# A change to a kernel

A Trainium2 kernel in Tile. Each change is traced through the code before it is run; then its result is given, and at the end why.

## The inputs

From the reference program:

~~~python
D_MODEL = 1024
BATCH = 1
SEQ = 512
DEPTH = 2
HEAD_DIM = 64
CHUNK = 64
FOX_HEADS = 4
FOX_BLOCK = 128
GLA_HEADS = 4
GLA_LOWRANK = 16
GLA_TAU = 16.0
RET_HEADS = 4
ROPE_THETA = 10000.0
SSD_HEADS = 8
SSD_GROUPS = 2
SSD_STATE = 64
SSD_CONV = 4
SSD_INNER = SSD_HEADS * HEAD_DIM
SSD_CONV_CH = SSD_INNER + 2 * SSD_GROUPS * SSD_STATE
FOX_W = FOX_HEADS * HEAD_DIM
GLA_W = GLA_HEADS * HEAD_DIM
RET_W = RET_HEADS * HEAD_DIM
N_BRANCH = 4
FFN_HIDDEN = ((8 * D_MODEL + 3 * 256 - 1) // (3 * 256)) * 256
NORM_EPS = 1e-6
IN_SPLITS = (FOX_W, FOX_W, FOX_W, FOX_HEADS,
             GLA_W, GLA_W, GLA_W, GLA_LOWRANK, GLA_W,
             RET_W, RET_W, RET_W, RET_W,
             SSD_INNER, SSD_CONV_CH, SSD_HEADS,
             N_BRANCH * D_MODEL)
N_IN = sum(IN_SPLITS)
kernel_name = 'hybrid_fox_gla_ret_ssd_trunk'
~~~

The reference program's inputs, by name, type and shape:

~~~text
x: float32 [1, 512, 1024]
positions: int32 [1, 512]
ln1: float32 [2, 1024]
ln2: float32 [2, 1024]
w_in: float32 [2, 1024, 8220]
fox_bf: float32 [2, 4]
fox_qn: float32 [2, 64]
fox_kn: float32 [2, 64]
gla_w2: float32 [2, 16, 256]
gla_b: float32 [2, 256]
gla_norm: float32 [2, 64]
ret_norm: float32 [2, 64]
ssd_conv_w: float32 [2, 4, 768]
ssd_conv_b: float32 [2, 768]
ssd_dt_bias: float32 [2, 8]
ssd_a_log: float32 [2, 8]
ssd_d: float32 [2, 8]
ssd_norm: float32 [2, 512]
w_up_a: float32 [2, 256, 1024]
w_up_b: float32 [2, 256, 1024]
w_up_c: float32 [2, 256, 1024]
w_up_d: float32 [2, 512, 1024]
w_out: float32 [2, 1024, 1024]
w_ffn_in: float32 [2, 1024, 5632]
w_ffn_out: float32 [2, 2816, 1024]
~~~

## The kernel

This version passes the check below. Parts that the changes do not touch are left out, as marked.

~~~python
import math
from contextlib import ExitStack
import numpy as np
import concourse.bass as bass
import concourse.tile as tile
from concourse import mybir
from concourse._compat import with_exitstack
F32 = mybir.dt.float32
F32R = mybir.dt.float32r
I32 = mybir.dt.int32
AF = mybir.ActivationFunctionType
ALU = mybir.AluOpType
AX = mybir.AxisListType
PSUM = bass.MemoryType.PSUM
P = 128
S = 512
D = 1024
KD = D // P
NB = S // P
FFN = 2816
NF = FFN // P
DEPTH = 2
NH = 4
EPS = 1e-6
BIG = -3.0e38
C_FQ, C_FK, C_FV, C_FF = 0, 256, 512, 768
C_GQ, C_GK, C_GV, C_GLR, C_GR = 772, 1028, 1284, 1540, 1556
C_RQ, C_RK, C_RV, C_RG = 1812, 2068, 2324, 2580
C_Z, C_X, C_DT, C_G = 2836, 3348, 4116, 4124
SLAB = 8
AHEAD = 2
WARM = 10
TILE = 5.2
LAG = 1
PACE = (4.5, 5.0, 5.0, 7.5)
WIDE = 256 + 28
PARTS = (6, 6, 6, 4)
PLAIN = 2
FRONT = 26 * 8 + 24 + 2 * 16 + 32 * 8 + 80 + 64 + 2 * PLAIN * KD
BLOCKS = FRONT + NF * KD
TOKEN = (10, 11, 12, 25, 26, 41, 42)
SLABS = DEPTH * BLOCKS // SLAB
HK = KD // 2
H = S // 2
QUADS = DEPTH * (NF - PLAIN) // 2 * 4
LOGG = np.log(1.0 - 2.0 ** (-5.0 - np.arange(NH, dtype=np.float64)))
def _const_parts():
    i = np.arange(P)
    same = (i[:, None] // 64) == (i[None, :] // 64)
# ... lines 50 to 62 left out
        for half in range(2):
# ... lines 64 to 67 left out
    one = np.ones((P, 1))
# ... lines 69 to 92 left out
def _layout(parts):
    off, at = {}, 0
    for n, w in parts:
        off[n] = (at, w)
        at += w
    return off, at
EXACT_OFF, EXACT_N = _layout([(n, a.shape[1]) for n, a in _const_parts()[0]])
CONST_OFF, CONST_N = _layout([(n, a.shape[1]) for n, a in _const_parts()[1]])
PAR_OFF, PAR_N = _layout([
# ... lines 102 to 104 left out
def _bits8(v):
    m, e = math.frexp(v)
    return math.ldexp(math.floor(m * 256) / 256, e)
def _two_pi_parts():
    r, out = 2 * math.pi, []
    for _ in range(3):
        c = _bits8(r)
        out.append(c)
        r -= c
    return out + [float(np.float32(r))]
@with_exitstack
def trunk(ctx: ExitStack, tc: tile.TileContext, keys, qkeys, xin, pos, wst, wsq, par, ext, cst, out):
    nc = tc.nc
    V, A, G, T = nc.vector, nc.scalar, nc.gpsimd, nc.tensor
    cp = ctx.enter_context(tc.tile_pool(name="cp", bufs=1))
    gap = [ctx.enter_context(tc.tile_pool(name="gap0", bufs=1))]
    wp = ctx.enter_context(tc.tile_pool(name="wp", bufs=3))
    gap.append(ctx.enter_context(tc.tile_pool(name="gap1", bufs=1)))
    bp = ctx.enter_context(tc.tile_pool(name="bp", bufs=1))
    np_ = ctx.enter_context(tc.tile_pool(name="np", bufs=4))
    sp = ctx.enter_context(tc.tile_pool(name="sp", bufs=3))
    pm = ctx.enter_context(tc.tile_pool(name="pm", bufs=4, space=PSUM))
    px = ctx.enter_context(tc.tile_pool(name="px", bufs=4, space=PSUM))
    uid = [0]
    def nm(s):
        uid[0] += 1
        return f"{s}{uid[0]}"
    def pad(pool, n):
        pool.tile([P, n // 4], F32, tag=nm("pad"), name=nm("pad"))
    def piece(tag, shift=0):
        t = wp.tile([P, SLAB * P + 64], F32R, tag=tag, name=nm(tag))
        return t[:, shift:shift + SLAB * P]
    pools = {}
    def phase(**bufs):
        if not pools:
            for g, n in zip(gap, (32, 256)):
                if n:
                    pad(g, n)
        st = ExitStack()
        pad(st.enter_context(tc.tile_pool(name=nm("gap"), bufs=1)), 128 if "fp" in bufs else 64)
        for n, b in bufs.items():
            pools[n] = st.enter_context(tc.tile_pool(name=nm(n), bufs=b, reuse_waits="tile"))
        return st
    def mixers():
        return phase(gp=2, vp=2, bd=1, tp=33)
    def TT(dtype=F32):
        return pools["tp"].tile([P, S], dtype, tag="t", name=nm("t"))
    def NT(dtype=F32):
        return np_.tile([P, S], dtype, tag="n", name=nm("n"))
    def FT(shape, dtype=F32):
        return pools["fp"].tile(shape, dtype, tag="f", name=nm("f"))
    def MM():
        return pm.tile([P, S], F32, tag="mm", name=nm("mm"))
    def MX():
        return px.tile([P, S], F32, tag="mx", name=nm("mx"))
    def SM(shape, tag, bufs=None):
        return sp.tile(shape, F32, tag=tag, name=nm(tag), bufs=bufs)
    def chunked(ap, n=NB):
        return ap.rearrange("p (c t) -> p c t", c=n)
    def mm(o, l, r, start, stop):
        T.matmul(o, lhsT=l, rhs=r, start=start, stop=stop, skip_group_check=True)
    def mm3(o, l, r, start, stop):
        (lh, ll), (rh, rl) = l, r
        mm(o, lh, rh, start, False)
        mm(o, lh, rl, False, False)
        mm(o, ll, rh, False, stop)
    def mm2(o, l, r, start, stop):
        pairs = [(a, r) for a in l] if isinstance(l, tuple) else [(l, b) for b in r]
        for i, (a, b) in enumerate(pairs):
            mm(o, a, b, start and i == 0, stop and i == 1)
    def split(src, hi, lo):
        seen["copy"] = A.copy(out=hi, in_=src)
        V.tensor_tensor(out=lo, in0=src, in1=hi.bitcast(F32), op=ALU.subtract)
        return hi, lo
    def split_tile(t):
        return split(t, TT(F32R), TT(F32R))
    def split_small(t, shape, tag):
        return split(t, sp.tile(shape, F32R, tag=tag + "h", name=nm(tag), bufs=1), sp.tile(shape, F32R, tag=tag + "l", name=nm(tag), bufs=1))
    seen = {"set": None, "last": None}
    def order(a, b):
        tc.add_manual_dep(a.ins, b.ins.name, mybir.DependencyInfo(mybir.DependencyClass.NoSync, mybir.DependencyReason.DATA), reason="table")
    def act(out, in_, func, **kw):
        want = {AF.Ln: "natural_log_exp_and_others", AF.Exp: "natural_log_exp_and_others", AF.Silu: "silu_and_others", AF.Sin: "silu_and_others", AF.Sigmoid: "sigmoid_and_others"}.get(func)
        pre = None
        if want and want != seen["set"]:
            pre = A.preload_act_table_set(want)
            if seen["last"] is not None:
                order(pre, seen["last"])
            seen["set"] = want
            seen["pre"] = pre
        i = A.activation(out=out, in_=in_, func=func, **kw)
        if want:
            order(i, seen["pre"])
            seen["last"] = i
        return i
    raw, ready = [], []
    cap = [SLABS]
    def load():
        n = len(raw)
        if n < SLABS:
            t = wp.tile([P, SLAB * P], F32, tag="wr", name=nm("wr"), bufs=2)
            for h in halves(n):
                nc.sync.dma_start(out=t[:, h], in_=wst[n][:, h])
            raw.append(t)
    def halves(n):
        cuts = (0, 4, 8) if n == 0 else (0, 8)
        return [slice(a * P, b * P) for a, b in zip(cuts, cuts[1:])]
    def convert():
        n = len(ready)
        if n < SLABS:
            far = n % (BLOCKS // SLAB) in TOKEN
            hi, lo = (piece("wh", 16), piece("wl", 48)) if far else (piece("wh"), piece("wl"))
            for h in halves(n):
                split(raw[n][:, h], hi[:, h], lo[:, h])
            ready.append((hi, lo))
            raw[n] = None
    def ahead(n):
        while len(ready) < min(SLABS, cap[0], n):
            if len(raw) == len(ready):
                load()
            convert()
    def block(*key, width=1):
        n = len(keys)
        if n % SLAB == 0:
            ahead(n // SLAB + AHEAD)
            if n // SLAB:
                ready[n // SLAB - 1] = None
        for i in range(width):
            keys.append(key[:-1] + (key[-1] + i * P,))
        i = n % SLAB
        hi, lo = ready[n // SLAB]
        sl = slice(i * P, (i + width) * P)
        return hi[:, sl], lo[:, sl]
    def wide(l, k):
        if k % 3 == 0:
            n = len(keys)
            assert n % SLAB == 0
            ahead(n // SLAB + AHEAD)
            keys.extend([("wide", l, k, 0)] * SLAB)
        hi, lo = ready[len(keys) // SLAB - 1]
        assert (len(keys) // SLAB - 1) % (BLOCKS // SLAB) in TOKEN
        sl = slice((k % 3) * WIDE, (k % 3 + 1) * WIDE)
        return hi[:, sl], lo[:, sl]
    scope = mixers()
    x = cp.tile([P, KD, S], F32, name="x")
    pr = cp.tile([P, DEPTH, PAR_N], F32, name="pr")
# ... lines 251 to 263 left out
    cs = cp.tile([P, CONST_N], F32, name="cs")
    cr = cp.tile([P, EXACT_N], F32R, name="cr")
    posi = []
    def fetch(out, in_):
        order(nc.sync.dma_start(out=out, in_=in_), behind)
    def constants():
        fetch(pr[:, 0, w:], par[:, 0, w:])
        for o in range(0, EXACT_N, S):
            n = min(S, EXACT_N - o)
            t = TT()
            fetch(t[:, :n], ext[:, o:o + n])
            G.tensor_copy(out=cr[:, o:o + n], in_=t[:, :n])
        fetch(cs, cst)
        posi.append(TT(I32))
        fetch(posi[0], pos)
        fetch(pr[:, 1:], par[:, 1:])
# ... lines 280 to 285 left out
    def C(n):
        o, w = CONST_OFF[n]
        return cs[:, o:o + w]
    def R(n):
        o, w = EXACT_OFF[n]
        return cr[:, o:o + w]
# ... lines 292 to 300 left out
    eps, one, hpi = C("eps"), C("one"), C("hpi")
    cosT = cp.tile([P, S], F32, name="cosT")
    sinT = cp.tile([P, S], F32, name="sinT")
    def rotary():
        ang = TT()
        V.tensor_copy(out=ang, in_=posi.pop())
        V.tensor_scalar(out=ang, in0=ang, scalar1=C("inv"), scalar2=None, op0=ALU.mult)
        n = TT()
        V.tensor_scalar(out=n, in0=ang, scalar1=1.0 / (2 * math.pi), scalar2=12582912.0, op0=ALU.mult, op1=ALU.add)
        V.tensor_scalar(out=n, in0=n, scalar1=-12582912.0, scalar2=None, op0=ALU.add)
        for c in _two_pi_parts():
            V.scalar_tensor_tensor(out=ang, in0=n, scalar=-c, in1=ang, op0=ALU.mult, op1=ALU.add)
        V.tensor_scalar(out=ang, in0=ang, scalar1=3.1415925, scalar2=-3.1415925, op0=ALU.min, op1=ALU.max)
# ... lines 314 to 316 left out
    def newton(r, total, width, a=None):
        a = TT() if a is None else a
        V.scalar_tensor_tensor(out=a, in0=total, scalar=width * EPS, in1=r, op0=ALU.add, op1=ALU.mult)
        V.scalar_tensor_tensor(out=a, in0=a, scalar=-0.5 / width, in1=r, op0=ALU.mult, op1=ALU.mult)
        V.scalar_tensor_tensor(out=r, in0=a, scalar=1.5, in1=r, op0=ALU.add, op1=ALU.mult)
    def rstd_of(total, width):
        r = NT()
        act(out=r, in_=total, func=AF.Ln, scale=1.0 / width, bias=eps)
        act(out=r, in_=r, func=AF.Exp, scale=-0.5)
        newton(r, total, width, NT())
        return r
    class Norm:
        def __init__(self, gain, shift=0):
            self.gain = gain
            self.hi, self.lo = (self.room(t, shift) for t in ("xh", "xl"))
            self.part = []
        def room(self, tag, shift):
            t = bp.tile([P, KD * S + P // 2], F32R, tag=tag, name=nm(tag))
            return t[:, shift:shift + KD * S].rearrange("p (k s) -> p k s", k=KD)
        def __getitem__(self, k):
            return self.hi[:, k], self.lo[:, k]
        def feed(self, k, squares=True):
            g = self.gain[:, k:k + 1]
            act(out=self.hi[:, k], in_=x[:, k], func=AF.Copy, scale=g)
            V.scalar_tensor_tensor(out=self.lo[:, k], in0=x[:, k], scalar=g, in1=self.hi[:, k].bitcast(F32), op0=ALU.mult, op1=ALU.subtract)
            if squares:
                self.square(k)
# ... lines 344 to 357 left out
        def rstd(self):
            ps = MM()
            mm2(ps, ones, split(self.sum, NT(F32R), NT(F32R)), True, True)
            self.r = rstd_of(ps, D)
        def turn(self):
            self.rt = SM([P, NB], "rt", 1)
            t = TT()
            V.tensor_tensor(out=chunked(t), in0=chunked(self.r), in1=ident.unsqueeze(1).broadcast_to([P, NB, P]), op=ALU.mult)
            V.tensor_reduce(out=self.rt, in_=chunked(t), axis=AX.X, op=ALU.add)
    def group(name, l, cols, src, nk, hook=None):
        ps = [MX() for _ in cols]
        for k in range(nk):
            if hook and k == 4:
                hook()
            for i, c in enumerate(cols):
                mm3(ps[i], block(name, l, k, c), src[k], k == 0, k == nk - 1)
        return ps
    def proj(name, l, c, src, nk):
        ps = MM()
        for k in range(nk):
            mm3(ps, block(name, l, k, c), src[k], k == 0, k == nk - 1)
        return ps
    def layer(l, n1, scope):
        sbd = pools["bd"].tile([P, 7, 2, P], F32, name=nm("sbd"))
        G.memset(sbd, 0.0)
        gp, vp = pools["gp"], pools["vp"]
        cap[0] = len(keys) // SLAB + FRONT // SLAB
        def PR(n):
            o, w = PAR_OFF[n]
            return pr[:, l, o:o + w]
        fill = []
        owed = [0.0]
        def pull(us):
            owed[0] += us
            while owed[0] > 0 and fill:
                cost, f = fill.pop(0)
                f()
                owed[0] -= cost
        def drain(gen, us):
            for want in gen:
                pull(us * (1 if want is None else want))
        def mix(a, b):
            n = max(len(a), len(b))
            return [t for i in range(n) for l_ in (a, b) for t in l_[i:i + 1]]
# ... lines 402 to 404 left out
        def conv(i, src):
            c = TT()
            V.tensor_scalar(out=c, in0=src, scalar1=cw[:, 18 + i:19 + i], scalar2=cb[:, i:i + 1], op0=ALU.mult, op1=ALU.add)
            for d in (1, 2, 3):
                kk = 3 - d
                V.scalar_tensor_tensor(out=c[:, d:], in0=src[:, :S - d], scalar=cw[:, kk * 6 + i:kk * 6 + i + 1], in1=c[:, d:], op0=ALU.mult, op1=ALU.add)
            act(out=c, in_=c, func=AF.Silu)
            xs[i] = c
        def scaled(ps, scale=None):
            t = TT()
            if scale is None:
                V.tensor_tensor(out=t, in0=ps, in1=n1.r, op=ALU.mult)
            else:
                V.scalar_tensor_tensor(out=t, in0=ps, scalar=scale, in1=n1.r, op0=ALU.mult, op1=ALU.mult)
            return t
        def first():
            for k in range(KD):
                n1.square(k, seen["copy"])
            constants()
# ... lines 424 to 434 left out
        def keep(dst, i, c, scale=None):
            def go():
                dst[i] = scaled(proj("w_in", l, c, n1, KD), scale)
            return TILE, go
        def tokmajor(dst, c, stacked=False):
            st = {}
            def go(half):
                def f():
                    if half == 0:
                        if not stacked:
                            dst.append(vp.tile([P, NB, 256], F32, tag="v", name=nm("v")))
# ... lines 446 to 469 left out
        gv = [vp.tile([P, NB, 256], F32, tag="v", name=nm("v"))]
# ... lines 471 to 478 left out
        for tb in range(NB):
# ... lines 480 to 484 left out
        V.tensor_tensor(out=v12, in0=v12, in1=sg, op=ALU.mult)
# ... lines 486 to 489 left out
        V.tensor_scalar(out=z12, in0=e12, scalar1=2.0, scalar2=None, op0=ALU.add)
        V.reciprocal(out=z12, in_=z12)
        V.tensor_tensor(out=z12, in0=z12, in1=e12, op=ALU.mult)
        V.tensor_tensor(out=e12, in0=z12, in1=z12, op=ALU.mult)
        acc = SM([P, NB, 12], "acc12", 1)
        V.tensor_scalar(out=acc, in0=e12, scalar1=2.0 / 17, scalar2=None, op0=ALU.mult)
        for d in (15, 13, 11, 9, 7, 5, 3):
            V.scalar_tensor_tensor(out=acc, in0=acc, scalar=2.0 / d, in1=e12, op0=ALU.add, op1=ALU.mult)
        V.scalar_tensor_tensor(out=acc, in0=acc, scalar=2.0, in1=z12, op0=ALU.add, op1=ALU.mult)
        s12 = SM([P, NB, 12], "s12", 1)
        V.scalar_tensor_tensor(out=s12, in0=v12, scalar=0.0, in1=acc, op0=ALU.max, op1=ALU.add)
        lf = SM([P, NB, 4], "lf", 1)
        V.tensor_scalar(out=lf, in0=s12[:, :, :4], scalar1=-1.0, scalar2=None, op0=ALU.mult)
        dt = s12[:, :, 4:]
        ea = SM([P, 8], "ea", 1)
        act(out=ea, in_=PR("alog"), func=AF.Exp)
        dta = SM([P, NB, 8], "dta", 1)
        V.scalar_tensor_tensor(out=dta, in0=dt, scalar=-1.0, in1=ea.unsqueeze(1).broadcast_to([P, NB, 8]), op0=ALU.mult, op1=ALU.mult)
        glrT = sp.tile([96, S], F32R, tag="glrT", name=nm("glrT"), bufs=1)
        G.memset(glrT.bitcast(F32), 1.0)
        w2 = sp.tile([96, 256], F32R, tag="w2", name=nm("w2"), bufs=1)
        A.copy(out=w2, in_=PR("w2")[:96])
        V.tensor_tensor(out=w2[64:], in0=PR("w2")[64:96], in1=w2[64:].bitcast(F32), op=ALU.subtract)
        ps = MX()
        for tb in range(NB):
            T.transpose(ps[:16, tb * P:(tb + 1) * P], glr[:, tb], ident)
        A.copy(out=glrT[:16], in_=ps[:16])
        V.tensor_tensor(out=glrT[32:48], in0=ps[:16], in1=glrT[:16].bitcast(F32), op=ALU.subtract)
        A.copy(out=glrT[64:80], in_=ps[:16])
        lfp = SM([P, NB, 4], "lfp", 1)
        V.memset(lfp[:, 0], 0.0)
        for tb in range(1, NB):
            V.tensor_tensor(out=lfp[:, tb], in0=lfp[:, tb - 1], in1=lf[:, tb - 1], op=ALU.add)
        dts = split_small(dta, [P, NB, 8], "dts")
        def stacked_rows(ps, n, blocks, low=None):
            t, r = TT(), TT(F32R)
            if n < 32:
                V.memset(t[:32], 0.0)
            V.tensor_tensor(out=chunked(t[:n]), in0=ps[:n, :P].unsqueeze(1).broadcast_to([n, NB, P]), in1=C(blocks)[:n].unsqueeze(2).broadcast_to([n, NB, P]), op=ALU.mult)
            if low is None:
                G.memset(r[64:].bitcast(F32), 0.0)
            else:
                G.tensor_copy(out=chunked(r[64:]), in_=C(low)[64:].unsqueeze(2).broadcast_to([64, NB, P]))
            A.copy(out=r[:32], in_=t[:32])
            V.tensor_tensor(out=r[32:64], in0=t[:32], in1=r[:32].bitcast(F32), op=ALU.subtract)
            return r
        def headnorm(pos_, gain, gates_, res):
            sq = []
            for po in pos_:
                t = TT()
                act(out=t, in_=po, func=AF.Square)
                sq.append(split_tile(t))
            yield
            pn, r = [], []
            for q in sq:
                ps = MX()
                mm2(ps, bones, q, True, True)
                pn.append(ps)
            yield
            for ps in pn:
                t = TT()
                act(out=t, in_=ps, func=AF.Ln, scale=1.0 / 64, bias=eps)
                r.append(t)
            for j, t in enumerate(r):
                act(out=t, in_=t, func=AF.Exp, scale=-0.5)
                newton(t, pn[j], 64)
                V.scalar_tensor_tensor(out=t, in0=pos_[j], scalar=gain, in1=t, op0=ALU.mult, op1=ALU.mult)
                V.tensor_tensor(out=t, in0=t, in1=gates_[j], op=ALU.mult)
                res[j] = split_tile(t)
        yd = [None] * 4
        def ssd():
            Bt, Ct = xs[4], xs[5]
            pw = MX()
            dflat = tuple(t.rearrange("p c h -> p (c h)") for t in dts)
            mm2(pw[:, :32], lst, dflat, True, True)
            mm2(pw[:, 32:64], ones, dflat, True, True)
            wend = SM([P, NB, 8], "wend", 1)
            act(out=wend.rearrange("p c h -> p (c h)"), in_=pw[:, :32], func=AF.Exp)
# ... lines 568 to 573 left out
            for c in range(NB):
                ts = slice(c * P, (c + 1) * P)
                for g in range(2):
                    gs = slice(64 * g, 64 * g + 64)
                    mm(pcb[g][:, ts], Bt[gs, ts], Ct[gs, ts], True, True)
            for ps in pcb:
                t = TT()
                V.tensor_tensor(out=chunked(t), in0=chunked(ps), in1=Uf.unsqueeze(1).broadcast_to([P, NB, P]), op=ALU.mult)
                cbm.append(t)
            yield
            ps = MX()
            for c in range(NB):
                T.transpose(ps[:, c * P:(c + 1) * P], Bt[:, c * P:(c + 1) * P], ident)
            btok = TT()
            A.copy(out=btok, in_=ps)
            ps = MX()
            mm(ps[:32, :P], dta.rearrange("p c h -> p (c h)"), Uf, True, True)
            rows = stacked_rows(ps, 32, "blk8")
            heads = stacked_rows(ps, 32, "blkc", "blkc")
            ch, cl = (sp.tile([32, P], F32R, tag=n, name=nm(n), bufs=1) for n in ("csh", "csl"))
            split(ps[:32, :P], ch, cl)
            pick = [TT(F32R), TT(F32R)]
            for n, t in enumerate(pick):
                part = selc[:, 4 * n:4 * n + 4]
                G.tensor_copy(out=chunked(t[:64]), in_=part[:64].bitcast(F32).unsqueeze(2).broadcast_to([64, NB, P]))
                for e, a, b in ((V, 64, ch), (G, 96, cl)):
                    e.tensor_tensor(out=chunked(t[a:a + 32]), in0=part[:32].bitcast(F32).unsqueeze(2).broadcast_to([32, NB, P]), in1=b.bitcast(F32).unsqueeze(1).broadcast_to([32, NB, P]), op=ALU.mult)
            sel = TT(F32R)
            G.tensor_copy(out=sel.rearrange("p (r g n) -> p r g n", r=4, g=2), in_=sel8.unsqueeze(3).broadcast_to([P, 4, 2, 64]))
            xdt, xdw = [], []
            for c in range(NB):
                ps = MX()
                for i in range(4):
                    T.transpose(ps[:, i * P:(i + 1) * P], xs[i][:, c * P:(c + 1) * P], ident)
                t = TT()
                V.tensor_tensor(out=chunked(t, 8), in0=chunked(ps, 8), in1=dt[:, c].unsqueeze(2).broadcast_to([P, 8, 64]), op=ALU.mult)
                xdt.append(t)
                if c < NB - 1:
                    w = TT()
                    G.tensor_tensor(out=chunked(w, 8), in0=chunked(t, 8), in1=wend[:, c].unsqueeze(2).broadcast_to([P, 8, 64]), op=ALU.mult)
                    xdw.append(w)
                if c % 2:
                    yield
            hst = [None] * NB
            hp = [TT(), TT()]
            prev = None
            for c in range(NB - 1):
                ps = MX()
                for g in range(2):
                    gs = slice(64 * g, 64 * g + 64)
                    mm(ps[gs, :256], btok[:, c * P + 64 * g:c * P + 64 * g + 64], xdw[c][:, g * 256:(g + 1) * 256], True, True)
                t = hp[c // 2][:, (c % 2) * 256:(c % 2 + 1) * 256]
                if prev is None:
                    V.tensor_copy(out=t, in_=ps[:, :256])
                else:
                    V.tensor_tensor(out=chunked(t, 4), in0=chunked(prev, 4), in1=dec[:, c].unsqueeze(2).broadcast_to([P, 4, 64]), op=ALU.mult)
                    V.tensor_tensor(out=t, in0=t, in1=ps[:, :256], op=ALU.add)
                prev = t
                hst[c + 1] = t
            ce = []
            for r in range(4):
                ps = MX()
                mm(ps[:, P:], sel[:, r * P:(r + 1) * P], rows[:, P:], True, True)
                t = TT()
                act(out=t[:, P:], in_=ps[:, P:], func=AF.Exp)
                G.tensor_tensor(out=t[:, P:], in0=t[:, P:], in1=Ct[:, P:], op=ALU.mult)
                ce.append(t)
                if r % 2:
                    yield
            for i in range(4):
                yd[i] = TT()
            def decays(hf, g):
                ms = []
                for cc in range(2):
                    c = 2 * hf + cc
                    ps = MX()
                    n = 2 * c + g
                    mm(ps, pick[n // 4][:, n % 4 * P:n % 4 * P + P], heads, True, True)
                    t = TT()
                    V.tensor_scalar(out=t, in0=ps, scalar1=0.0, scalar2=None, op0=ALU.min)
                    act(out=t, in_=t, func=AF.Exp)
                    V.tensor_tensor(out=chunked(t), in0=chunked(t), in1=cbm[g][:, c * P:(c + 1) * P].unsqueeze(1).broadcast_to([P, 4, P]), op=ALU.mult)
                    ms.append(t)
                return ms
            def output(hf, g, ms):
                gs = slice(64 * g, 64 * g + 64)
                po = MX()
                pv = po.rearrange("p (i c t) -> p i c t", i=2, c=2)
                cells = [(cc, ii, hh) for cc in range(2) for ii in range(2) for hh in range(2)]
                def out_of(cc, ii, hh):
                    return pv[64 * hh:64 * hh + 64, ii, cc]
                for cc, ii, hh in cells:
                    r = 2 * ii + hh
                    hd = 4 * g + r
                    mm(out_of(cc, ii, hh), xdt[2 * hf + cc][:, hd * 64:(hd + 1) * 64], ms[cc][:, r * P:(r + 1) * P], cc == 0 and ii == 0, False)
                cells = [x for x in cells if 2 * hf + x[0] > 0]
                for cc, ii, hh in cells:
                    r = 2 * ii + hh
                    c = 2 * hf + cc
                    mm(out_of(cc, ii, hh), hst[c][gs, r * 64:(r + 1) * 64], ce[r][gs, c * P:(c + 1) * P], False, (cc, ii) == cells[-1][:2])
                for ii in range(2):
                    i = 2 * g + ii
                    ts = slice(hf * 256, hf * 256 + 256)
                    V.scalar_tensor_tensor(out=yd[i][:, ts], in0=xs[i][:, ts], scalar=PR("dsk")[:, i:i + 1], in1=po[:, ii * 256:(ii + 1) * 256], op0=ALU.mult, op1=ALU.add)
            units = [(hf, g) for hf in range(2) for g in range(2)]
            ms = None
            for n in range(5):
                nxt = decays(*units[n]) if n < 4 else None
                yield
                if n:
                    output(*units[n - 1], ms)
                ms = nxt
            for i in range(4):
                G.tensor_tensor(out=yd[i], in0=yd[i], in1=sz[i], op=ALU.mult)
            yield
            tot = []
            for g in range(2):
                sq = []
                for ii in range(2):
                    t = TT()
                    act(out=t, in_=yd[2 * g + ii], func=AF.Square)
                    sq.append(t)
                V.tensor_tensor(out=sq[0], in0=sq[0], in1=sq[1], op=ALU.add)
                tot.append(split_tile(sq[0]))
            yield
            pn = []
            for g in range(2):
                ps = MX()
                mm2(ps, ones, tot[g], True, True)
                pn.append(ps)
            yield
            for g in range(2):
                r = rstd_of(pn[g], 256)
                for ii in range(2):
                    i = 2 * g + ii
                    V.scalar_tensor_tensor(out=yd[i], in0=yd[i], scalar=PR("sn")[:, i:i + 1], in1=r, op0=ALU.mult, op1=ALU.mult)
                    yd[i] = split_tile(yd[i])
        gq, gk = [None] * 2, [None] * 2
        gates = {}
        yb = [None] * 2
        def gla():
            la, pl = [], []
            for half in range(2):
                ps = MX()
                pv = ps.rearrange("p (c n) -> p c n", c=2)
                for b in range(2):
                    tb = 2 * half + b
                    mm(pv[:, b], glrT[:, tb * P:(tb + 1) * P], w2, True, True)
                pl.append(ps)
                t = TT()
                act(out=t, in_=ps, func=AF.Abs)
                la.append(t)
            for t in la:
                act(out=t, in_=t, func=AF.Exp, scale=-1.0)
            for h_, t in enumerate(la):
                act(out=t, in_=t, func=AF.Ln, bias=one)
                V.scalar_tensor_tensor(out=t, in0=pl[h_], scalar=0.0, in1=t, op0=ALU.min, op1=ALU.subtract)
                la[h_] = t
            yield 2
            qd, ki, ke, dcs = [], [], [], []
            for j in range(2):
                ps = MX()
                for tb in range(NB):
                    o = (tb % 2) * 256 + j * P
                    mm(ps[:, tb * P:(tb + 1) * P], la[tb // 2][:, o:o + P], ubd.bitcast(F32), True, True)
                e = TT()
                act(out=e, in_=ps, func=AF.Exp, scale=1.0 / 16)
# ... lines 741 to 751 left out
                G.tensor_tensor(out=e, in0=gk[j], in1=e, op=ALU.mult)
                qd.append(gq[j])
                ki.append(en)
                ke.append(e)
                dcs.append(dc)
            yield
            at = {}
            for j in range(2):
                pa = [MX(), MX()]
                for tb in range(NB):
                    ts = slice(tb * P, (tb + 1) * P)
                    for half in range(2):
                        hs = slice(64 * half, 64 * half + 64)
                        mm(pa[half][:, ts], ki[j][hs, ts], qd[j][hs, ts], True, True)
                for half, ps in enumerate(pa):
                    t = TT()
                    tv, pv = chunked(t), chunked(ps)
                    G.memset(tv[:64, :, 64:], 0.0)
                    A.copy(out=tv[:64, :, :64], in_=pv[:64, :, :64])
                    V.tensor_copy(out=tv[64:], in_=pv[64:])
                    G.affine_select(out=t, in_=t, pattern=[[0, NB], [1, P]], compare_op=ALU.is_ge, fill=0.0, base=0, channel_multiplier=-1)
                    at[j, half] = t
                yield
            kt = []
            for j in range(2):
                ps = MX()
                for tb in range(NB):
                    T.transpose(ps[:, tb * P:(tb + 1) * P], ke[j][:, tb * P:(tb + 1) * P], ident)
                t = TT()
                A.copy(out=t, in_=ps)
                kt.append(t)
            yield
            pk = [MX(), MX()]
            for par_ in range(2):
                rs = slice(64 * par_, 64 * par_ + 64)
                pv = pk[par_].rearrange("p (c j n) -> p c j n", c=NB, j=2)
                for tb in range(NB):
                    if par_ and tb == NB - 1:
                        continue
                    for j in range(2):
                        for half in range(2):
                            hd = 2 * j + half
                            mm(pv[64 * half:64 * half + 64, tb, j], kt[j][rs, tb * P + 64 * half:tb * P + 64 * half + 64], gv[0][rs, tb, hd * 64:(hd + 1) * 64], True, True)
            for n in range(7):
                pv = pk[n % 2].rearrange("p (c j n) -> p c j n", c=NB, j=2)[:, n // 2]
                for half in range(2):
                    hs = slice(64 * half, 64 * half + 64)
                    if n == 0:
                        V.tensor_copy(out=sbd[hs, 0, :, hs], in_=pv[hs])
                    else:
                        for j in range(2):
                            V.scalar_tensor_tensor(out=sbd[hs, n, j, hs], in0=sbd[hs, n - 1, j, hs], scalar=dcs[j][hs, n:n + 1], in1=pv[hs, j], op0=ALU.mult, op1=ALU.add)
            yield
            pos_ = [MX(), MX()]
            for j, po in enumerate(pos_):
                for tb in range(NB):
                    ts = slice(tb * P, (tb + 1) * P)
                    for half in range(2):
                        hd = 2 * j + half
                        mm(po[64 * half:64 * half + 64, ts], gv[0][:, tb, hd * 64:(hd + 1) * 64], at[j, half][:, ts], tb == 0, False)
            for j, po in enumerate(pos_):
                for n in range(1, 8):
                    cs_ = slice(n * 64, (n + 1) * 64)
                    for half in range(2):
                        hs = slice(64 * half, 64 * half + 64)
                        mm(po[hs, cs_], sbd[hs, n - 1, j, hs], qd[j][hs, cs_], False, n == 7)
            yield
            yield from headnorm(pos_, PR("gn"), gates["r"][:2], yb)
        rq, rk, rv = [None] * 2, [None] * 2, []
        yc = [None] * 2
        def ret():
            pp = []
            sr = [split_tile(t) for t in rq + rk]
            yield 0.8
            for t in sr:
                ps = MX()
                mm2(ps, perm, t, True, True)
                pp.append(ps)
            yield
            for ps, t in zip(pp, rq + rk):
                u = TT()
                V.tensor_tensor(out=u, in0=ps, in1=sinT, op=ALU.mult)
                G.tensor_tensor(out=t, in0=t, in1=cosT, op=ALU.mult)
                V.tensor_tensor(out=t, in0=t, in1=u, op=ALU.add)
            yield
            qd = []
            for j in range(2):
                t = TT()
                G.tensor_tensor(out=chunked(t), in0=chunked(rq[j]), in1=qdec[:, j].unsqueeze(1).broadcast_to([P, NB, P]), op=ALU.mult)
                qd.append(t)
            ms = {}
            for j in range(2):
                pa = [MX(), MX()]
                for tb in range(NB):
                    ts = slice(tb * P, (tb + 1) * P)
                    for half in range(2):
                        hs = slice(64 * half, 64 * half + 64)
                        mm(pa[half][:, ts], rk[j][hs, ts], rq[j][hs, ts], True, True)
                for half, ps in enumerate(pa):
                    t = TT()
                    V.tensor_tensor(out=chunked(t), in0=chunked(ps), in1=dret[:, 2 * j + half].unsqueeze(1).broadcast_to([P, NB, P]), op=ALU.mult)
                    ms[j, half] = t
                yield
            kt = []
            for j in range(2):
# ... lines 857 to 861 left out
                kt.append(t)
            yield
            ps = MX()
            pv = ps[:, :384].rearrange("p (c j n) -> p c j n", c=3, j=2)
            for c in range(3):
                for j in range(2):
# ... lines 868 to 895 left out
        def fox_squares():
            for t in fq + fk:
                u = TT()
                act(out=u, in_=t, func=AF.Square)
                fsq.append(split_tile(u))
        cq = SM([P, 16], "cq", 1)
        frows = []
        def fox_sums():
            ps = MX()
            mm(ps[:, :16], Uf, lf.rearrange("p c h -> p (c h)"), True, False)
            mm(ps[:, :16], ones.bitcast(F32), lfp.rearrange("p c h -> p (c h)"), False, True)
            V.tensor_copy(out=cq, in_=ps[:, :16])
        def fox_rows():
            ps = MX()
            T.transpose(ps[:16, :P], cq, ident)
            frows.append(stacked_rows(ps, 16, "blk4"))
        def fox():
# ... lines 913 to 950 left out
            def score(j, half, qb):
                hd = 2 * j + half
                hs = slice(64 * half, 64 * half + 64)
                W = (qb + 1) * P
# ... lines 955 to 967 left out
                return z
            def value(hd, runs, zs, po):
                ps, W = MX(), 0
                at = []
# ... lines 972 to 978 left out
                for (kb, q0), o in zip(runs, at):
# ... lines 980 to 984 left out
                    mm(po[:, cols], v, lo[:, o:o + n], False, kb >= 2 * (q0 // 2))
            def finish(hd, po, t):
                hs = slice(64 * (hd % 2), 64 * (hd % 2) + 64)
                u = TT()
                A.copy(out=u[:64], in_=po[64:])
                V.tensor_tensor(out=t[hs], in0=po[:64], in1=u[:64], op=ALU.add)
                if hd % 2:
                    ya[hd // 2] = split_tile(t)
# ... lines 993 to 1022 left out
        def silus(cols):
            tiles = []
            gates["r"] = tiles
            def go(i, c):
                def f():
                    tiles.append(scaled(proj("w_in", l, c, n1, KD)))
                    if i == len(cols) - 1:
                        for t in tiles:
                            act(out=t, in_=t, func=AF.Silu)
                return f
            return [(TILE, go(i, c)) for i, c in enumerate(cols)]
        def gate_quad(b, q):
            st = {}
            def go(i):
                def f():
                    if i == 0:
                        st["t"] = gp.tile([P, 4, S], F32, tag="g", name=nm("g"))
                        gates.setdefault(b, []).append(st["t"])
                    ps = proj("w_in", l, C_G + b * D + (4 * q + i) * P, n1, KD)
                    V.tensor_tensor(out=st["t"][:, i], in0=ps, in1=n1.r, op=ALU.mult)
                    if i == 3:
                        act(out=st["t"], in_=st["t"], func=AF.Sigmoid)
                return f
            return [(TILE, go(i)) for i in range(4)]
        def ups(b, ys_, name, quad, first, last):
            def go(d):
                def f():
# ... lines 1050 to 1063 left out
        def up_of(b, q):
            ys_, name = {0: (ya, "w_up_a"), 1: (yb, "w_up_b"), 2: (yc, "w_up_c"), 3: (yd, "w_up_d")}[b]
            return ups(b, ys_, name, q, b == 3, b == 0)
# ... lines 1067 to 1082 left out
        def resid(ps, d, norm):
            V.tensor_tensor(out=x[:, d], in0=ps, in1=x[:, d], op=ALU.add)
            if norm is not None:
                norm.feed(d)
        m = merged
        for i, ps in enumerate(group("w_out", l, [P * d for d in range(4)], m, KD)):
# ... lines 1089 to 1098 left out
        tb_ = {n: tuple(pools["tq"].tile([P, HK, H], F32R, tag=n + h, name=nm(n + h)) for h in "hl") for n in ("t1", "t2", "t3")}
# ... lines 1100 to 1112 left out
            def make(n, f):
                t = FT([P, HK, H])
                for i in range(2):
                    a, b = f(i)
                    V.tensor_tensor(out=t[:, 2 * i:2 * i + 2], in0=a, in1=b, op=ALU.subtract)
                split(t, *tb_[n])
                return t
# ... lines 1120 to 1123 left out
        RIGHT = {1: "b11", 2: "b21", 3: "b22", 4: "t4", 5: "t1", 6: "t2", 7: "t3"}
        LATE = (1, 2, 4)
        OF = {1: "11", 2: "12", 4: "22"}
        def strassen(units):
# ... lines 1128 to 1137 left out
            def load(u):
                for q, (dk, dm) in (("11", (0, 0)), ("12", (HK, 0)), ("21", (0, 1)), ("22", (HK, 1))):
                    if q == "22":
                        t = wp.tile([P, SLAB * P], F32, tag="wr", name=nm("wr"), bufs=2)
                    else:
                        t = pools["rp"].tile([P, SLAB * P], F32, tag="rq", name=nm("rq"))
                    j = len(qkeys) // SLAB
                    for base in (0, FFN):
                        qkeys.extend([("w_ffn_in", l, k + dk, base + (units[u] + dm) * P) for k in range(HK)])
                    nc.sync.dma_start(out=t, in_=wsq[j])
                    st[u][q] = t, j
            def sub(o, a, b, op=ALU.subtract):
                V.tensor_tensor(out=o, in0=a, in1=b, op=op)
                return o
            def LT():
                return pools["lp"].tile([P, SLAB * P], F32R, tag="l", name=nm("l"))
            def early(u, p):
                t, j = st[u][OF[p]]
                lo = piece("wl", 32)
                A.activation(out=lo, in_=t, func=AF.Copy, scale=-1.0)
                G.dma_start(out=lo, in_=wsq[j], accum_op=ALU.add)
                st[u]["lo", p] = lo
            def prep(u, p):
# ... lines 1161 to 1167 left out
                if p == 6:
                    s1 = wp.tile([P, SLAB * P], F32, tag="wr", name=nm("wr"), bufs=2)
# ... lines 1170 to 1181 left out
            def upto(what, n, f, want):
                while done_[what] < min(n, len(stream)):
                    u, p = stream[done_[what]]
                    done_[what] += 1
                    if want(p):
                        f(u, p)
            def begin(i):
                if i < 0:
                    if not done_["early"]:
                        load(0)
                    upto("early", -i, early, lambda p: p in LATE)
                    return
                upto("prep", i + 3, prep, lambda p: True)
                upto("early", i + 6, early, lambda p: p in LATE)
            def product(u, p):
                s = st[u]
                hi, lo = s.pop(p)
                if p in (1, 2, 5):
                    s["abc"[(1, 2, 5).index(p)]] = [MM(), MM()] if p == 1 else [MX(), MX()]
                bank = s["b" if p == 2 else "c" if p in (3, 5) else "a"]
                rh, rl = tb_[RIGHT[p]]
                for g in range(2):
                    for k in range(HK):
                        sl = slice((HK * g + k) * P, (HK * g + k + 1) * P)
                        mm3(bank[g][:, :H], (hi[:, sl], lo[:, sl]), (rh[:, k], rl[:, k]), p in (1, 2, 5) and k == 0, k == HK - 1)
            def collect(u, p, have):
                s = st[u]
                left, right = slice(0, H), slice(H, S)
                def copy(n):
                    for g in range(2):
                        s[n, g] = pools["ep"].tile([P, H], F32, tag="e", name=nm("e"))
                        A.copy(out=s[n, g], in_=s["a"][g][:, :H])
                def plus(n, bank, i, cols):
                    for g in range(2):
                        V.tensor_tensor(out=s["t"][g][:, i, cols], in0=s[bank][g][:, :H], in1=s.pop((n, g)), op=ALU.add)
# ... lines 1217 to 1230 left out
            def run():
                for i, (u, p) in enumerate(stream):
                    begin(i)
                    if i >= len(stream) - 2:
                        ahead(len(keys) // SLAB + AHEAD - len(stream) + 1 + i)
                    product(u, p)
                    collect(u, p, None)
                assert done_["prep"] == len(stream)
            return begin, run
        acts = []
        def swiglu(a, u):
            V.tensor_tensor(out=a, in0=a, in1=n2.r.unsqueeze(1).broadcast_to([P, 2, S]), op=ALU.mult)
            act(out=a, in_=a, func=AF.Silu)
            V.tensor_tensor(out=a, in0=a, in1=u, op=ALU.mult)
            hi, lo = split(a, FT([P, 2, S], F32R), FT([P, 2, S], F32R))
            acts.extend((hi[:, i], lo[:, i]) for i in range(2))
        def ready_for(n):
            m = PLAIN if n == 0 else sum(PARTS[:n])
            return strassen(list(range(m, sum(PARTS[:n + 1]), 2)))
        nn = None
        begin, run = ready_for(0)
        def hook():
            sums()
            begin(-2)
# ... lines 1255 to 1261 left out
        V.tensor_tensor(out=a, in0=a, in1=u, op=ALU.mult)
# ... lines 1263 to 1272 left out
            def done(ps, d):
                t = FT([P, 2, S])[:, 0]
                V.tensor_tensor(out=t, in0=ps, in1=n2.r, op=ALU.mult)
                V.tensor_tensor(out=x[:, d], in0=x[:, d], in1=t, op=ALU.add)
                if end and not last:
                    nn.feed(d)
                elif end:
                    nc.sync.dma_start(out=out[:, d], in_=x[:, d])
# ... lines 1281 to 1319 left out
def _params(inp):
    f = np.float32
    par = np.zeros((P, DEPTH, PAR_N), f)
    def put(l, n, a):
        o, w = PAR_OFF[n]
        par[:a.shape[0], l, o:o + w] = a
    def col(v):
        return v.reshape(-1, P).T
    for l in range(DEPTH):
        put(l, "ln1", col(inp["ln1"][l]))
        put(l, "ln2", col(inp["ln2"][l]))
        for n, s in (("fqn", "fox_qn"), ("fkn", "fox_kn"), ("gn", "gla_norm"), ("rn", "ret_norm")):
            put(l, n, np.tile(inp[s][l], 2)[:, None])
# ... lines 1333 to 1343 left out
def kernel(**inputs):
# ... lines 1345 to 1352 left out
    aps = {n: nc.dram_tensor(f"in_{n}_dram", list(s), t, kind="ExternalInput").ap() for n, (s, t) in shapes.items()}
    out = nc.dram_tensor("out_0_dram", [P, KD, S], F32, kind="ExternalOutput").ap()
# ... lines 1355 to 1381 left out
~~~

## The check

Each version is built for the chip and then run in the instruction-level simulator with its race detector on. The run must end, and the outputs must be finite and agree with the reference within bounds. A version can fail by a data race, a semaphore race, a deadlock, NaN or inf, wrong values, a read of memory that it has not written, or a refusal by the build. The simulator fills memory that was never written with NaN and refuses most reads of bytes that still belong to an earlier tile. Tile gives a tile its slot at its first write; tiles of one tag take their slots in the order in which the code first writes them, while other ready work may be reordered; a deadlock over slots is found when the kernel is built. The race detector takes semaphore waits and drains, with what follows from them, as order. Queue order serves between TensorE's matmuls and transposes, except in the row-tile case below; on another engine it does not order a compute instruction's write after an earlier compute instruction's read, whatever the distance. It also counts as data races, when nothing orders them, two engines on one PSUM bank and 32-partition quadrant, reads included; two matmuls from different row tiles of one tiling mode into one bank and quadrant; and two Pool instructions in which different Q7 cores both read or both write the same 16 partitions, the cores being counted from each operand's start partition. A wait on an engine's compute instruction covers its earlier compute instructions. Most reads of SBUF or PSUM bytes last written under another tensor's name are refused, padding included.

## Change 1, to the kernel above

~~~diff
--- before.py
+++ after.py
@@ -533,7 +533,9 @@
             A.copy(out=r[:32], in_=t[:32])
             V.tensor_tensor(out=r[32:64], in0=t[:32], in1=r[:32].bitcast(F32), op=ALU.subtract)
             return r
-        def headnorm(pos_, gain, gates_, res):
+        def cells(t):
+            return t.rearrange("p (j c t) -> p j c t", j=2, c=NB)
+        def headnorm(pos_, gain, gates_, res, parity=False):
             sq = []
             for po in pos_:
                 t = TT()
@@ -554,6 +556,13 @@
                 act(out=t, in_=t, func=AF.Exp, scale=-0.5)
                 newton(t, pn[j], 64)
                 V.scalar_tensor_tensor(out=t, in0=pos_[j], scalar=gain, in1=t, op0=ALU.mult, op1=ALU.mult)
+                if parity:
+                    for i in range(2):
+                        g = gates_[i].rearrange("p (c n t) -> p c n t", c=NB, n=2)[:, :, j]
+                        V.tensor_tensor(out=g, in0=cells(t)[:, i], in1=g, op=ALU.mult)
+                        if j:
+                            res[i] = split_tile(gates_[i])
+                    continue
                 V.tensor_tensor(out=t, in0=t, in1=gates_[j], op=ALU.mult)
                 res[j] = split_tile(t)
         yd = [None] * 4
@@ -655,22 +664,29 @@
                     V.tensor_tensor(out=chunked(t), in0=chunked(t), in1=cbm[g][:, c * P:(c + 1) * P].unsqueeze(1).broadcast_to([P, 4, P]), op=ALU.mult)
                     ms.append(t)
                 return ms
+            po_ = []
             def output(hf, g, ms):
-                gs = slice(64 * g, 64 * g + 64)
-                po = MX()
-                pv = po.rearrange("p (i c t) -> p i c t", i=2, c=2)
-                cells = [(cc, ii, hh) for cc in range(2) for ii in range(2) for hh in range(2)]
-                def out_of(cc, ii, hh):
-                    return pv[64 * hh:64 * hh + 64, ii, cc]
-                for cc, ii, hh in cells:
-                    r = 2 * ii + hh
-                    hd = 4 * g + r
-                    mm(out_of(cc, ii, hh), xdt[2 * hf + cc][:, hd * 64:(hd + 1) * 64], ms[cc][:, r * P:(r + 1) * P], cc == 0 and ii == 0, False)
-                cells = [x for x in cells if 2 * hf + x[0] > 0]
-                for cc, ii, hh in cells:
-                    r = 2 * ii + hh
-                    c = 2 * hf + cc
-                    mm(out_of(cc, ii, hh), hst[c][gs, r * 64:(r + 1) * 64], ce[r][gs, c * P:(c + 1) * P], False, (cc, ii) == cells[-1][:2])
+                def out_of(g, cc, ii, hh):
+                    return po_[g].rearrange("p (i c t) -> p i c t", i=2, c=2)[64 * hh:64 * hh + 64, ii, cc]
+                if g == 0:
+                    po_[:] = [MX(), MX()]
+                    first = True
+                    for cc in range(2):
+                        c = 2 * hf + cc
+                        for ii in range(2) if c else ():
+                            for hh in range(2):
+                                r = 2 * ii + hh
+                                for gg in range(2):
+                                    gs = slice(64 * gg, 64 * gg + 64)
+                                    mm(out_of(gg, cc, ii, hh), hst[c][gs, r * 64:(r + 1) * 64], ce[r][gs, c * P:(c + 1) * P], first, False)
+                            first = False
+                po = po_[g]
+                for cc in range(2):
+                    for ii in range(2):
+                        for hh in range(2):
+                            r = 2 * ii + hh
+                            hd = 4 * g + r
+                            mm(out_of(g, cc, ii, hh), xdt[2 * hf + cc][:, hd * 64:(hd + 1) * 64], ms[cc][:, r * P:(r + 1) * P], False, cc == 1 and ii == 1)
                 for ii in range(2):
                     i = 2 * g + ii
                     ts = slice(hf * 256, hf * 256 + 256)
@@ -755,23 +771,24 @@
                 ke.append(e)
                 dcs.append(dc)
             yield
-            at = {}
+            pa = [MX(), MX()]
             for j in range(2):
-                pa = [MX(), MX()]
                 for tb in range(NB):
-                    ts = slice(tb * P, (tb + 1) * P)
-                    for half in range(2):
-                        hs = slice(64 * half, 64 * half + 64)
-                        mm(pa[half][:, ts], ki[j][hs, ts], qd[j][hs, ts], True, True)
-                for half, ps in enumerate(pa):
-                    t = TT()
-                    tv, pv = chunked(t), chunked(ps)
-                    G.memset(tv[:64, :, 64:], 0.0)
-                    A.copy(out=tv[:64, :, :64], in_=pv[:64, :, :64])
-                    V.tensor_copy(out=tv[64:], in_=pv[64:])
-                    G.affine_select(out=t, in_=t, pattern=[[0, NB], [1, P]], compare_op=ALU.is_ge, fill=0.0, base=0, channel_multiplier=-1)
-                    at[j, half] = t
-                yield
+                    for par_ in range(2):
+                        rs = slice(64 * par_, 64 * par_ + 64)
+                        ts = slice(tb * P + 64 * par_, tb * P + 64 * par_ + 64)
+                        for half in range(2):
+                            hs = slice(64 * half, 64 * half + 64)
+                            mm(cells(pa[half])[rs, j, tb], ki[j][hs, ts], qd[j][hs, ts], True, True)
+            at = []
+            for half, ps in enumerate(pa):
+                t = TT()
+                (A.copy if half else V.tensor_copy)(out=t, in_=ps)
+                for par_ in range(2):
+                    u = t[64 * par_:64 * par_ + 64]
+                    G.affine_select(out=u, in_=u, pattern=[[0, 8], [1, 64]], compare_op=ALU.is_ge, fill=0.0, base=0, channel_multiplier=-1)
+                at.append(cells(t))
+            yield
             kt = []
             for j in range(2):
                 ps = MX()
@@ -782,13 +799,11 @@
                 kt.append(t)
             yield
             pk = [MX(), MX()]
-            for par_ in range(2):
-                rs = slice(64 * par_, 64 * par_ + 64)
-                pv = pk[par_].rearrange("p (c j n) -> p c j n", c=NB, j=2)
-                for tb in range(NB):
-                    if par_ and tb == NB - 1:
-                        continue
-                    for j in range(2):
+            for tb in range(NB):
+                for j in range(2):
+                    for par_ in range(2 if tb < NB - 1 else 1):
+                        rs = slice(64 * par_, 64 * par_ + 64)
+                        pv = pk[par_].rearrange("p (c j n) -> p c j n", c=NB, j=2)
                         for half in range(2):
                             hd = 2 * j + half
                             mm(pv[64 * half:64 * half + 64, tb, j], kt[j][rs, tb * P + 64 * half:tb * P + 64 * half + 64], gv[0][rs, tb, hd * 64:(hd + 1) * 64], True, True)
@@ -801,22 +816,23 @@
                     else:
                         for j in range(2):
                             V.scalar_tensor_tensor(out=sbd[hs, n, j, hs], in0=sbd[hs, n - 1, j, hs], scalar=dcs[j][hs, n:n + 1], in1=pv[hs, j], op0=ALU.mult, op1=ALU.add)
-            yield
+            yield 2
             pos_ = [MX(), MX()]
-            for j, po in enumerate(pos_):
+            for j in range(2):
                 for tb in range(NB):
-                    ts = slice(tb * P, (tb + 1) * P)
-                    for half in range(2):
-                        hd = 2 * j + half
-                        mm(po[64 * half:64 * half + 64, ts], gv[0][:, tb, hd * 64:(hd + 1) * 64], at[j, half][:, ts], tb == 0, False)
-            for j, po in enumerate(pos_):
-                for n in range(1, 8):
-                    cs_ = slice(n * 64, (n + 1) * 64)
+                    for par_ in range(2):
+                        rs = slice(64 * par_, 64 * par_ + 64)
+                        for half in range(2):
+                            hd = 2 * j + half
+                            mm(cells(pos_[par_])[64 * half:64 * half + 64, j, tb], gv[0][rs, tb, hd * 64:(hd + 1) * 64], at[half][rs, j, tb], j == 0 and tb == 0, False)
+            for n in range(1, 8):
+                cs_ = slice(n * 64, (n + 1) * 64)
+                for j in range(2):
                     for half in range(2):
                         hs = slice(64 * half, 64 * half + 64)
-                        mm(po[hs, cs_], sbd[hs, n - 1, j, hs], qd[j][hs, cs_], False, n == 7)
-            yield
-            yield from headnorm(pos_, PR("gn"), gates["r"][:2], yb)
+                        mm(cells(pos_[n % 2])[hs, j, n // 2], sbd[:, n - 1, j, hs], qd[j][:, cs_], False, j == 1 and n > 5)
+            yield
+            yield from headnorm(pos_, PR("gn"), gates["r"][:2], yb, True)
         rq, rk, rv = [None] * 2, [None] * 2, []
         yc = [None] * 2
         def ret():
~~~

### Trace

**Step 1. Hunks.**
- `cells(t)`: a new helper that views a [128, 512] tile as [128, j=2, c=4, t=64].
- `headnorm`: a `parity` path that multiplies into `gates_[i]` in place and splits it after j = 1.
- `output` in `ssd`: two MX banks are taken at g == 0, inter-state products go first for both g, then intra products.
- `gla` scores: two MX banks instead of four, 64-wide cells, two `at` tiles, and `affine_select` on 64-partition halves.
- `pk`: loop order only.
- `pos_`: banks indexed by chunk parity. Intra products have K = 64 and inter products use `sbd[:, ...]` with K = 128.
- Yields: one score yield goes and one becomes `yield 2`.

**Step 2. Names.** Is `cells` still shadowed in `output`? The old local list is removed. The new `first` there is local and is assigned and read only under `if g == 0`. `po_[:] = ...` mutates the outer list without rebinding it, and g = 1 always follows g = 0 in `units`.

**Step 3. `output`, accumulate bits.** Take hf = 0.
- cc = 0 gives c = 0 and an empty loop, so `first` stays True, because `first = False` sits inside the `ii` loop.
- At cc = 1, ii = 0, hh = 0 and 1, both gg use start = True. Each clears one bank over partitions 0-63 or 64-127.
- ii = 1 runs with start False onto clear bits and overwrites.
- The intra products at cc = 0 then find clear bits and overwrite, and those at cc = 1 add.

For hf = 1, c = 2, ii = 0 carries the start and every cell gets inter first, then intra. The Trainium skill's PSUM page gives this rule: a first matmul clears the bank's bits on the quadrants it writes, and a later one overwrites where the bit is clear. Stop falls on cc = 1, ii = 1, the last cells written.

**Step 4. `output`, row tiles.** Do rows 0-63 and 64-127 meet in one bank? `hst[c][gs, ...]` with gg = 0 writes only `po_[0]`, and gg = 1 only `po_[1]`. The following `xdt` products have K = 128, a different tiling mode, so TensorE queue order serves. No conflict here.

**Step 5. `output`, slots.** `po_[1]` is first written in output(0,0) and last read in output(0,1). Between them decays(1,0) takes two MX. Can the four slots close a cycle? output(0,1) needs no new slot and needs only `ms` from decays(0,1), already computed. decays(1,0) needs slots held by earlier decays tiles and `po_[0]`, which DVE empties without waiting for them. Any MX taken by a fill likewise precedes no first write that output(0,1) needs. The held bank costs overlap but makes no cycle.

**Step 6. Scores.** `pa[half]` receives only products with rows `hs`, so row tile half matches bank half. For j = 1, tb = 2, par_ = 1, `ts` is 320:384, output partitions are 64-127 and columns are 256 + 128 to 256 + 191. All 2 × 4 × 64 = 512 columns are written on all 128 partitions before the full copy. Every product is a complete group, so a repeated start clears only bits. half = 0 is copied by DVE and half = 1 by ACT, from different banks.

**Step 7. Mask.** The old tile zeroed keys 0-63 against queries 64-127, and causal selection removed the opposite corner. Only the two 64 × 64 diagonal blocks survived, exactly what is now computed. For par_ = 1 the operand begins at partition 64. Is `channel_multiplier` applied to 64..127 or to 0..63? With the first, t − p is always negative and the half would be zero. The Trainium skill does not say. The check counts Pool cores from the operand's start partition, which agrees with an operand-relative channel, and the unchanged `base=0` on both halves requires it. This remains the one unsettled semantic point.

**Step 8. Pool cores.** The par_ = 1 select uses cores 0-3 on partitions 64-127, while a full-width Pool op uses cores 4-7 there. Are two such accesses unordered? Before the select, the slot's earlier owner is released to the V or A copy that first writes `t`, and the select waits on that copy. Afterwards TensorE reads `at[half][rs, ...]`, waiting on the select, and the slot's next owner waits for those matmuls. The two selects touch disjoint partitions. Between users of this slot, order follows through semaphore waits; a full-width Pool op on another tile is not covered by this chain.

**Step 9. `pk`.** par_ = 1 at tb = 3 is still skipped. Row tile par_ writes only `pk[par_]`. The set of products is unchanged, and n = 6 reads `pk[0]`, c = 3, which is written.

**Step 10. `pos_`.** Intra: `gv[0][rs, ...]` and `at[half][rs, j, tb]` share start partition, both 64 rows, and row tile par_ goes to bank par_. Start at j = 0, tb = 0 is issued for both halves and both banks, clearing all four quadrants of each.

Inter: n = 1 goes to bank 1, c = 0; n = 4 to bank 0, c = 2; n = 7 to bank 1, c = 3. `cs_` for n = 4 is 256:320, that cell's queries. K = 128 is another tiling mode than the K = 64 products, so it follows in queue order. Stops at j = 1 for n = 6 and 7 are each bank's last.

Who writes the off-diagonal rows of `sbd[:, n - 1, j, hs]`? `G.memset(sbd, 0.0)` covers the tile under that name, and the printed state writes touch only `[hs, ..., hs]`. The other head's rows of `qd` multiply zero. Part of `ret` is left out, so any use of `sbd` there is not judged.

**Step 11. `headnorm`.** Partitions remain (half, d), so `bones` sums each head properly and `gain` per partition still fits. For j = 0 and i = 1, g is `gates_[1]` at [128, 4, even chunk, 64], against `cells(t)[:, 1]`, also [128, 4, 64]. j = 1 fills the odd chunks and then splits. Each gate element is multiplied once, in an identical in-place pattern. `ret` keeps the default path.

**Step 12. Pacing and space.** The removed yield is balanced by `yield 2`, so the pull total is unchanged. TT use falls by two tiles; MX use in scores falls from four banks to two.

**Step 13. Forecast.** No certain fault was found. The riskiest access is the full-K read `sbd[:, n - 1, j, hs]`, closed by `G.memset(sbd, 0.0)`; next is the mask's channel origin on the upper half, which would show as wrong values. A pass is expected.

Verdict before the run: it passes the check (chance of passing: 83 in 100).

### Result

The version passed the check. It also gave the right result on a Trainium2 chip.

## Why change 1 passed

A near version failed with a data race:

~~~text
PsumBankConflict: PSUM bank conflict (core 0): PE WRITE(mx332_1934) and the earlier PE WRITE(mx332_1934) both use PSUM bank 5, partitions 0-31, and nothing orders them: the earlier instruction is PE instruction #1078 and engine PE is only synchronized with PE instructions through #999. PSUM collision: two Tensor Engine matmuls from different row tiles (stationary operands at SBUF partitions 64 and 0, tiling mode 64x64) write the same PSUM bank quadrant (partitions 0-63 and 0-63) without ordering. The PE array runs different row tiles of one tiling mode concurrently; on trn2 this is NRT error 1004 (PSUM_COLLISION) at 4 or more fp32 columns per matmul and silently wrong sums at 1-2 columns.
[cut]
~~~

From that version to this one:

~~~diff
--- before.py
+++ after.py
@@ -831,5 +831,5 @@
                     for half in range(2):
                         hs = slice(64 * half, 64 * half + 64)
-                        mm(cells(pos_[n % 2])[hs, j, n // 2], sbd[hs, n - 1, j, hs], qd[j][hs, cs_], False, j == 1 and n > 5)
+                        mm(cells(pos_[n % 2])[hs, j, n // 2], sbd[:, n - 1, j, hs], qd[j][:, cs_], False, j == 1 and n > 5)
             yield
             yield from headnorm(pos_, PR("gn"), gates["r"][:2], yb, True)
~~~

The easiest place to break is the inter-state product into `pos_`. This change sorts those banks by chunk parity, so the intra products `gv[0][rs, tb, ...]` put row tile `par_` into bank `pos_[par_]` on both partition halves. The inter product then writes the same banks.

The near version read `sbd[hs, n - 1, j, hs]` and `qd[j][hs, cs_]`, K = 64. At n = 1, half = 0 it runs from rows 0-63 into `pos_[1]`, partitions 0-63, where `par_` = 1 had just written from rows 64-127. The message has exactly those terms: stationary operands at partitions 64 and 0, mode 64x64, both writing partitions 0-63. That these two matmuls are the pair is likely; the message names only an id for the earlier one.

Here `sbd[:, n - 1, j, hs]` and `qd[j][:, cs_]` take all 128 rows, so there is no second row tile of one mode. The message states the rule, and the Trainium skill's PSUM page warns of the same collision. The added rows are zero from `G.memset(sbd, 0.0)`.

The kernel before the change used K = 64 inter products too, but its intra products were K = 128 and row tile `hs` wrote only partitions `hs`.

The trace in hindsight. The forecast was right. Step 10 decided it: "K = 128 is another tiling mode than the K = 64 products", with the zero rows traced to the memset. No step that bears on this conflict is false, but Step 5's "output(0,1) needs no new slot" holds for MX slots alone: that call makes the first writes of `yd[2]` and `yd[3]`, which take `TT` slots. Step 13 ranked that same read riskiest but named only the zero fill as its closure, while the near run shows that the row count matters as much. Step 7 left the channel origin of `affine_select` open and leaned on the code's own `base=0`; the correct values settle that the channel counts from the operand's start. Step 5's remark on MX taken by fills rests partly on lines left out; the build's success settles that no slot cycle exists. Step 10 rightly set `ret` aside as left out.

To carry over. When matmuls with K = 64 are regrouped so that a bank is chosen by row half, list for each bank and quadrant every row tile that writes it, later accumulating products included; full-height operands with zeroed extra rows avoided the conflict here.
